# A change to a kernel

A Trainium2 kernel in Tile. Each change is traced through the code before it is run; then its result is given, and at the end why.

## The inputs

From the reference program:

~~~python
D_MODEL = 2048
BATCH = 1
SEQ = 512
DEPTH = 1
CHUNK = 64
D_MIX = D_MODEL
D_REC = D_MIX // 2
REC_BLOCKS = 8
REC_BLOCK_W = D_REC // REC_BLOCKS
CONV_W = 4
LRU_C = 8.0
D_ATT = D_MIX - D_REC
HEAD_DIM = 128
N_HEADS = D_ATT // HEAD_DIM
Q_BLOCK = 128
D_FF = -(-8 * D_MODEL // (3 * 256)) * 256
D_IN = 2 * D_REC + 3 * D_ATT + N_HEADS
EPS = 1e-6
kernel_name = "hymba_rglru_fox_adaln_block"
_drawn_inputs = setup_inputs
def setup_inputs(seed: int = 0) -> dict:
    key = jax.random.key(seed)
    ks = jax.random.split(key, 24)
    f32 = jnp.float32
    nrm = lambda k, shape, s: jax.random.normal(k, shape, f32) * s
    a0 = jax.random.uniform(ks[10], (DEPTH, D_REC), f32, 0.9, 0.999)
    return {
        'x': jax.random.normal(ks[0], (BATCH, SEQ, D_MODEL), f32),
        'c': jax.random.normal(ks[1], (BATCH, D_MODEL), f32),
        'w_ada': nrm(ks[2], (DEPTH, D_MODEL, 6 * D_MODEL), 0.5 * D_MODEL ** -0.5),
        'b_ada': nrm(ks[3], (DEPTH, 6 * D_MODEL), 0.02),
        'g_mix': 1.0 + nrm(ks[4], (DEPTH, D_MODEL), 0.02),
        'w_in': nrm(ks[5], (DEPTH, D_MODEL, D_IN), D_MODEL ** -0.5),
        'conv_w': nrm(ks[6], (DEPTH, CONV_W, D_REC), CONV_W ** -0.5),
        'conv_b': nrm(ks[7], (DEPTH, D_REC), 0.02),
        'w_gate_a': nrm(ks[8], (DEPTH, REC_BLOCKS, REC_BLOCK_W, REC_BLOCK_W), REC_BLOCK_W ** -0.5),
        'b_gate_a': nrm(ks[9], (DEPTH, D_REC), 0.02),
        'w_gate_x': nrm(ks[11], (DEPTH, REC_BLOCKS, REC_BLOCK_W, REC_BLOCK_W), REC_BLOCK_W ** -0.5),
        'b_gate_x': nrm(ks[12], (DEPTH, D_REC), 0.02),
        'lru_logit': jnp.log(a0) - jnp.log1p(-a0),
        'b_forget': 2.0 + nrm(ks[13], (DEPTH, N_HEADS), 0.5),
        'g_q': 1.0 + nrm(ks[14], (DEPTH, HEAD_DIM), 0.02),
        'g_k': 1.0 + nrm(ks[15], (DEPTH, HEAD_DIM), 0.02),
        'g_out_rec': 1.0 + nrm(ks[16], (DEPTH, D_REC), 0.02),
        'g_out_att': 1.0 + nrm(ks[17], (DEPTH, D_ATT), 0.02),
        'w_out': nrm(ks[18], (DEPTH, D_MIX, D_MODEL), D_MIX ** -0.5),
        'g_ffn': 1.0 + nrm(ks[19], (DEPTH, D_MODEL), 0.02),
        'w_up': nrm(ks[20], (DEPTH, D_MODEL, 2 * D_FF), D_MODEL ** -0.5),
        'w_down': nrm(ks[21], (DEPTH, D_FF, D_MODEL), D_FF ** -0.5),
    }
def setup_inputs(seed=0):
    import zlib
    import numpy as np
    out = dict(_drawn_inputs(seed))
    spreads = {}
    factors = {'g_mix': 8.0,
     'conv_b': 5.128,
     'b_gate_a': 25.655,
     'b_gate_x': 24.035,
     'g_q': 8.0,
     'g_k': 8.0,
     'g_out_rec': 25.243,
     'g_out_att': 24.831,
     'g_ffn': 8.0}
    for name, (base, spread) in spreads.items():
        noise = np.random.default_rng([zlib.crc32(name.encode()), seed]).standard_normal(out[name].shape)
        drawn = base * np.exp(spread * noise) if base else spread * noise
        out[name] = __import__('jax').numpy.asarray(drawn.astype(out[name].dtype))
    for name, factor in factors.items():
        out[name] = (out[name] * factor).astype(out[name].dtype)
    return out
~~~

## The kernel

This version passes the check below.

~~~python
from contextlib import ExitStack
import concourse.bass as bass
import concourse.tile as tile
from concourse import mybir
from concourse.masks import make_identity
from concourse._compat import with_exitstack
F32 = mybir.dt.float32
F32R = mybir.dt.float32r
AF = mybir.ActivationFunctionType
ALU = mybir.AluOpType
AX = mybir.AxisListType
P = 128
D = 2048
S = 512
KT = D // P
NT = S // P
D_REC = 1024
NB = 8
NH = 8
DFF = 5632
FT = DFF // P
EPS = 1e-6
LRU_C = 8.0
GELU_C = 0.044715
GELU_S = 0.7978845608028654
HEAD_DIM = 128
NEG = -1.0e30
SH1, SC1, GT1, SH2, SC2, GT2 = range(6)
V_BADA, V_GMIX, V_GFFN = 0, 96, 112
V_CW, V_CB, V_BA, V_BX, V_LAM, V_GREC, V_GATT, V_GQ, V_GK = 128, 160, 168, 176, 184, 192, 200, 208, 209
NVEC = 210
AHEAD = 2000
RAW = 2
LATE = -400
ADA_LATE = -300
SPILL_LATE = -900
POOL_ADA = (GT1, SC2, SH2)
PARTS = [8, 8, 8, 8, 8, 4]
def R(ap):
    return ap.bitcast(F32R)
@with_exitstack
def block_kernel(ctx, tc, xT, crow, adaT, vecs, bfr, w1, wyr, wqkv0, wqkv, wgate, wout, wup, wdown, outT):
    nc = tc.nc
    PSUM = bass.MemoryType.PSUM
    cp = ctx.enter_context(tc.tile_pool(name="cp", bufs=1))
    wp = ctx.enter_context(tc.tile_pool(name="wp", bufs=3))
    ap_ = ctx.enter_context(tc.tile_pool(name="ap", bufs=2))
    pgp = ctx.enter_context(tc.tile_pool(name="pgp", bufs=1))
    sp = ctx.enter_context(tc.tile_pool(name="sp", bufs=4))
    psa = ctx.enter_context(tc.tile_pool(name="psa", bufs=4, space=PSUM))
    psm = ctx.enter_context(tc.tile_pool(name="psm", bufs=4, space=PSUM))
    drp = ctx.enter_context(tc.tile_pool(name="drp", bufs=1, space=bass.MemoryType.DRAM))
    TAGS = {"h": 32, "b": 16, "c": 16, "d": 4}
    def page(name, tag, shape=None):
        return pgp.tile(shape or [P, S], F32, tag=tag, name=name, bufs=TAGS[tag])
    def acc(name):
        return psa.tile([P, S], F32, tag="acc", name=name)
    def misc(name):
        return psm.tile([P, S], F32, tag="misc", name=name, bufs=3)
    def rgp(name):
        return psm.tile([P, S], F32, tag="rg", name=name, bufs=1)
    def small(w, name, bufs=4):
        return sp.tile([P, w], F32, tag=f"s{w}_{bufs}", name=name, bufs=bufs)
    c_b = cp.tile([P, D], F32, name="c_b")
    for hf in range(2):
        cs = slice(hf * 1024, (hf + 1) * 1024)
        nc.sync.dma_start(out=c_b[:, cs], in_=crow[:, cs].broadcast_to([P, 1024]))
        nc.scalar.activation(c_b[:, cs], c_b[:, cs], AF.Silu)
    vec = cp.tile([P, NVEC], F32, name="vec")
    nc.sync.dma_start(out=vec, in_=vecs)
    ident = cp.tile([P, P], F32, name="ident")
    make_identity(nc, ident)
    ones = cp.tile([P, P], F32, name="ones")
    nc.gpsimd.memset(ones, 1.0)
    mhalf = cp.tile([P, 8], F32, name="mhalf")
    nc.gpsimd.memset(mhalf, -0.5)
    dmask = cp.tile([P, P], F32, name="dmask")
    nc.gpsimd.memset(dmask, 0.0)
    nc.gpsimd.affine_select(out=dmask, in_=dmask, pattern=[[-1, P]], compare_op=ALU.is_ge,
                            fill=NEG, base=0, channel_multiplier=1)
    triu = cp.tile([P, P], F32, name="triu")
    nc.gpsimd.affine_select(out=triu, in_=ones, pattern=[[1, P]], compare_op=ALU.is_ge,
                            fill=0.0, base=0, channel_multiplier=-1)
    bfb = cp.tile([P, NH], F32, name="bfb")
    nc.sync.dma_start(out=bfb, in_=bfr.broadcast_to([P, NH]))
    def vcol(base, i=0):
        return vec[:, base + i:base + i + 1]
    ada_acc = [cp.tile([P, 2, KT], F32, name=f"ada_acc{j}") for j in range(6)]
    mods = [cp.tile([P, KT], F32, name=f"mod{j}") for j in range(6)]
    def ada_block(j, i):
        for hf in range(2):
            t = ap_.tile([P, 1024], F32, tag="ada", name=f"ada{j}_{i}_{hf}")
            nc.sync.dma_start(out=t, in_=adaT[j * KT + i, :, hf * 1024:(hf + 1) * 1024])
            cs = c_b[:, hf * 1024:(hf + 1) * 1024]
            ac = ada_acc[j][:, hf, i:i + 1]
            if j in POOL_ADA and i % 3 == 2:
                nc.gpsimd.tensor_mul(t, t, cs)
                nc.scalar.activation(t, t, AF.Copy, accum_out=ac)
            else:
                nc.vector.scalar_tensor_tensor(out=t, in0=t, scalar=1.0, in1=cs, op0=ALU.mult, op1=ALU.mult, accum_out=ac)
    def ada_fast(j, i):
        for hf in range(2):
            cs = slice(hf * 1024, (hf + 1) * 1024)
            if hf:
                t = pgp.tile([P, 1024], F32, tag="qk", name=f"adf{j}_{i}", bufs=2)
            else:
                t = ap_.tile([P, 1024], F32, tag="ada", name=f"ada{j}_{i}")
            nc.sync.dma_start(out=t, in_=adaT[j * KT + i, :, cs])
            nc.vector.scalar_tensor_tensor(out=t, in0=t, scalar=1.0, in1=c_b[:, cs],
                                           op0=ALU.mult, op1=ALU.mult, accum_out=ada_acc[j][:, hf, i:i + 1])
    def ada_fin(j):
        nc.vector.tensor_add(mods[j], ada_acc[j][:, 0, :], ada_acc[j][:, 1, :])
        nc.vector.tensor_add(mods[j], mods[j], vec[:, V_BADA + j * KT:V_BADA + (j + 1) * KT])
    pending = []
    def ada_some(n):
        with tc.high_priority(offset=ADA_LATE):
            for _ in range(n):
                if pending:
                    pending.pop(0)()
    def queue_ada(j, fin=None):
        for i in range(KT):
            pending.append(lambda j=j, i=i: ada_block(j, i))
        last = pending.pop()
        def tail():
            last()
            ada_fin(j)
            if fin:
                fin()
        pending.append(tail)
    def split_to(src, name, tag):
        hi, lo = page(name + "h", tag), page(name + "l", tag)
        nc.scalar.activation(R(hi), src, AF.Copy)
        nc.vector.tensor_sub(R(lo), src, hi)
        return hi, lo
    def wsplit(raw_ap, n, name, eng=None):
        hi = wp.tile([P, 1024], F32, tag="whi", name=name + "h")
        lo = wp.tile([P, 1024], F32, tag="wlo", name=name + "l")
        nc.scalar.activation(R(hi[:, :n]), raw_ap, AF.Copy)
        (eng or nc.vector).tensor_sub(R(lo[:, :n]), raw_ap, hi[:, :n])
        return hi, lo
    def mm(ps, l, r, start, stop):
        nc.tensor.matmul(ps, lhsT=R(l), rhs=R(r), start=start, stop=stop)
    def stream(src, kts, width, name, pool_lo=False, raw_hook=None):
        for q in range(len(kts) // 4):
            with tc.high_priority(offset=AHEAD):
                raw = wp.tile([P, 2048], F32, tag="raw", name=f"{name}r{q}", bufs=RAW)
                nc.sync.dma_start(out=raw[:, :4 * width], in_=src[kts[q * 4] // 4])
            if raw_hook:
                raw_hook(q, raw)
            for hf in range(2):
                with tc.high_priority(offset=AHEAD):
                    hi, lo = wsplit(raw[:, hf * 2 * width:(hf + 1) * 2 * width], 2 * width, f"{name}{q}_{hf}",
                                    nc.gpsimd if pool_lo and hf else None)
                for k2 in range(2):
                    yield kts[q * 4 + hf * 2 + k2], hi[:, k2 * width:(k2 + 1) * width], lo[:, k2 * width:(k2 + 1) * width]
    def fm_group(src, kts, act, name, width=512, ps=None, hooks=None, **kw):
        nf = width // P
        if ps is None:
            ps = [acc(f"{name}p{f}") for f in range(nf)]
        for n, (kt, hi, lo) in enumerate(stream(src, kts, width, name, **kw)):
            ah, al = act[kt]
            for f in range(nf):
                fs = slice(f * P, (f + 1) * P)
                st, en = n == 0, n == len(kts) - 1
                mm(ps[f], hi[:, fs], ah, st, False)
                mm(ps[f], hi[:, fs], al, False, False)
                mm(ps[f], lo[:, fs], ah, False, en)
            for fn in hooks.get(n, ()) if hooks else ():
                fn()
        return ps
    def tm_group(src, act, name, width, hooks=None, **kw):
        ps = [acc(f"{name}p{t}") for t in range(NT)]
        for n, (kt, hi, lo) in enumerate(stream(src, list(range(KT)), width, name, **kw)):
            ah, al = act[kt]
            for t in range(NT):
                ts = slice(t * P, (t + 1) * P)
                st, en = n == 0, n == KT - 1
                mm(ps[t][:, :width], ah[:, ts], hi, st, False)
                mm(ps[t][:, :width], ah[:, ts], lo, False, False)
                mm(ps[t][:, :width], al[:, ts], hi, False, en)
            for fn in hooks.get(n, ()) if hooks else ():
                fn()
        return ps
    def rms_rstd(ssum, out, n):
        nc.gpsimd.tensor_scalar(out=out, in0=ssum, scalar1=1.0 / n, scalar2=EPS, op0=ALU.mult, op1=ALU.add)
        nc.gpsimd.tensor_tensor(out, out, mhalf[:, :out.shape[-1]], ALU.pow)
    def rstd_bcast(ssq, n, name):
        ps = rgp(name + "a")
        for t in range(NT):
            nc.tensor.matmul(ps[:, t:t + 1], lhsT=ssq[:, t * P:(t + 1) * P], rhs=ones[:, 0:1], start=True, stop=True)
        tok = small(NT, name + "t")
        nc.vector.tensor_copy(out=tok, in_=ps[:, :NT])
        rms_rstd(tok, tok, n)
        pb = rgp(name + "b")
        for t in range(NT):
            nc.tensor.matmul(pb[:, t * P:(t + 1) * P], lhsT=tok[:, t:t + 1].broadcast_to([P, P]), rhs=ident,
                             start=True, stop=True)
        out = cp.tile([P, S], F32, name=name, tag="rstd_b", bufs=2)
        nc.scalar.activation(out, pb, AF.Copy)
        return out
    def square_acc(ssq, src, first, name, tag):
        if first:
            nc.scalar.activation(ssq, src, AF.Square)
        else:
            sq = page(name, tag)
            nc.scalar.activation(sq, src, AF.Square)
            nc.gpsimd.tensor_add(ssq, ssq, sq)
    def log1p_exp(dst, z, w, name):
        e = small(w, name + "e", 2)
        s = small(w, name + "s", 2)
        q = small(w, name + "q", 2)
        nc.scalar.activation(e, z, AF.Abs)
        nc.scalar.activation(e, e, AF.Exp, scale=-1.0)
        nc.vector.tensor_scalar_add(s, e, 2.0)
        nc.vector.reciprocal(s, s)
        nc.vector.tensor_mul(s, s, e)
        nc.vector.tensor_mul(q, s, s)
        nc.vector.tensor_scalar(out=dst, in0=q, scalar1=2.0 / 15.0, scalar2=2.0 / 13.0, op0=ALU.mult, op1=ALU.add)
        for k in (11, 9, 7, 5, 3, 1):
            nc.vector.tensor_mul(dst, dst, q)
            nc.vector.tensor_scalar_add(dst, dst, 2.0 / k)
        nc.vector.tensor_mul(dst, dst, s)
    ssq_x = cp.tile([P, S], F32, name="ssq_x", tag="ssq", bufs=2)
    bg = cp.tile([P, KT], F32, name="bg")
    nc.vector.tensor_scalar_add(bg, vec[:, V_BADA + SC1 * KT:V_BADA + (SC1 + 1) * KT], 1.0)
    def load_x(kt, name):
        t = ap_.tile([P, S], F32, tag="x", name=f"{name}{kt}", bufs=2)
        nc.sync.dma_start(out=t, in_=xT[kt])
        return t
    A = []
    hp = []
    xs = []
    w1ps = [acc(f"w1p{f}") for f in range(4)] + [misc(f"w1p{f}") for f in range(4, 7)] + [rgp("w1p7")]
    for kt in range(KT):
        ada_fast(SC1, kt)
        xt = page(f"x{kt}", "b")
        nc.sync.dma_start(out=xt, in_=xT[kt])
        xs.append(xt)
        raws = [page(f"w1r{kt}_{i}", "d") for i in range(2)]
        for i in range(2):
            nc.sync.dma_start(out=raws[i], in_=w1[kt][:, i * 512:(i + 1) * 512])
        a = cp.tile([P, 1], F32, name=f"A{kt}")
        nc.vector.scalar_tensor_tensor(out=a, in0=ada_acc[SC1][:, 0, kt:kt + 1], scalar=ada_acc[SC1][:, 1, kt:kt + 1],
                                       in1=bg[:, kt:kt + 1], op0=ALU.add, op1=ALU.add)
        nc.vector.tensor_mul(a, a, vcol(V_GMIX, kt))
        A.append(a)
        h, l = page(f"hph{kt}", "h"), page(f"hpl{kt}", "h")
        nc.scalar.activation(R(h), xt, AF.Copy, scale=a)
        nc.vector.scalar_tensor_tensor(out=R(l), in0=xt, scalar=a, in1=h, op0=ALU.mult, op1=ALU.subtract)
        hp.append((h, l))
        wh = wp.tile([P, 1024], F32, tag="whi", name=f"w1h{kt}")
        wl = wp.tile([P, 1024], F32, tag="wlo", name=f"w1l{kt}")
        for i in range(2):
            cs = slice(i * 512, (i + 1) * 512)
            nc.scalar.activation(R(wh[:, cs]), raws[i], AF.Copy)
            nc.vector.tensor_sub(R(wl[:, cs]), raws[i], wh[:, cs])
        square_acc(ssq_x, xt, kt == 0, f"sqx{kt}", "c")
        for f in range(8):
            fs = slice(f * P, (f + 1) * P)
            mm(w1ps[f], wh[:, fs], h, kt == 0, False)
            mm(w1ps[f], wh[:, fs], l, False, False)
            mm(w1ps[f], wl[:, fs], h, False, kt == KT - 1)
    xr = []
    for f in range(8):
        t = page(f"xr{f}", "c")
        if f % 2:
            nc.vector.tensor_copy(out=t, in_=w1ps[f])
        else:
            nc.scalar.activation(t, w1ps[f], AF.Copy)
        xd = drp.tile([P, S], F32, name=f"xrd{f}")
        with tc.high_priority(offset=SPILL_LATE):
            nc.sync.dma_start(out=xd, in_=t)
        xr.append(xd)
    rstd_x = rstd_bcast(ssq_x, D, "rstd_x")
    hs_ = []
    sh1 = []
    def make_h(kt):
        s1 = cp.tile([P, 1], F32, name=f"sh1_{kt}")
        nc.vector.scalar_tensor_tensor(out=s1, in0=ada_acc[SH1][:, 0, kt:kt + 1], scalar=ada_acc[SH1][:, 1, kt:kt + 1],
                                       in1=vcol(V_BADA + SH1 * KT, kt), op0=ALU.add, op1=ALU.add)
        sh1.append(s1)
        t = xs[kt]
        nc.scalar.activation(t, t, AF.Copy, scale=A[kt])
        nc.gpsimd.tensor_mul(t, t, rstd_x)
        h, l = page(f"hh{kt}", "h"), page(f"hl{kt}", "h")
        nc.scalar.activation(R(h), t, AF.Identity, bias=s1)
        nc.vector.scalar_tensor_tensor(out=R(l), in0=t, scalar=s1, in1=h, op0=ALU.add, op1=ALU.subtract)
        hs_.append((h, l))
    def sh1_block(kt):
        ada_fast(SH1, kt)
        make_h(kt)
    hk0 = {}
    for kt in range(10):
        hk0.setdefault(kt * 8 // 5, []).append(lambda kt=kt: sh1_block(kt))
    yr0 = fm_group(wyr[0], list(range(KT)), hp, "yr0", hooks=hk0)
    yr = []
    for f in range(4):
        t = page(f"yr{f}", "c")
        nc.vector.tensor_mul(t, yr0[f], rstd_x)
        yd = drp.tile([P, S], F32, name=f"yrd{f}")
        with tc.high_priority(offset=SPILL_LATE):
            nc.sync.dma_start(out=yd, in_=t)
        yr.append(yd)
    queue_ada(GT1)
    queue_ada(SC2)
    queue_ada(SH2)
    queue_ada(GT2)
    def add(hooks, n, *fns):
        hooks.setdefault(n, []).extend(fns)
        return hooks
    def ada1():
        ada_some(1)
    cum = cp.tile([P, NT, NH], F32, name="cum")
    cum_d = drp.tile([NT * NH, P], F32, name="cum_d")
    y_att = [None] * NH
    ssq_att = None
    def forget(ps):
        z = cp.tile([P, NT * NH], F32, name="z")
        z3 = z.rearrange("p (t h) -> p t h", t=NT)
        for t in range(NT):
            nc.vector.tensor_add(z3[:, t, :], ps[t][:, 384:392], bfb)
        def rest():
            lf = cp.tile([P, NT * NH], F32, name="lf")
            log1p_exp(lf, z, NT * NH, "lf")
            nc.vector.scalar_tensor_tensor(out=lf, in0=z, scalar=0.0, in1=lf, op0=ALU.min, op1=ALU.subtract)
            pc = rgp("pc")
            nc.tensor.matmul(pc[:, 0:32], lhsT=triu, rhs=lf, start=True, stop=True)
            nc.tensor.matmul(pc[:, 32:64], lhsT=ones, rhs=lf, start=True, stop=True)
            tot = cp.tile([P, 2, 32], F32, name="tot")
            nc.vector.tensor_copy(out=tot.rearrange("p a b -> p (a b)"), in_=pc[:, 0:64])
            cumf = cum.rearrange("p t h -> p (t h)")
            nc.vector.tensor_copy(out=cumf[:, 0:8], in_=tot[:, 0, 0:8])
            run = tot[:, 1, 0:8]
            for t in range(1, NT):
                nc.vector.tensor_add(cumf[:, t * 8:(t + 1) * 8], tot[:, 0, t * 8:(t + 1) * 8], run)
                if t < NT - 1:
                    nc.vector.tensor_add(tot[:, 1, t * 8:(t + 1) * 8], tot[:, 1, t * 8:(t + 1) * 8], run)
                    run = tot[:, 1, t * 8:(t + 1) * 8]
            pt = rgp("pt")
            nc.tensor.transpose(out=pt[:32, :P], in_=cumf, identity=ident)
            ct = cp.tile([P, P], F32, name="ct")
            nc.vector.tensor_copy(out=ct[:32, :], in_=pt[:32, :P])
            nc.sync.dma_start(out=cum_d, in_=ct[:32, :])
        return rest
    cum_v = cum_d.rearrange("(t h) p -> h t p", h=NH)
    gqs = cp.tile([P, 1], F32, name="gqs")
    nc.vector.tensor_scalar_mul(gqs, vcol(V_GQ), HEAD_DIM ** -0.5)
    def head_evac(h, ps):
        qk = pgp.tile([P, NT, 2 * P], F32, tag="qk", name=f"qk{h}", bufs=2)
        vh = page(f"vh{h}", "d", [P, NT, P])
        vl = page(f"vl{h}", "d", [P, NT, P])
        for t in range(NT):
            if t % 2:
                nc.vector.tensor_copy(out=qk[:, t, :], in_=ps[t][:, 0:256])
            else:
                nc.scalar.activation(qk[:, t, :], ps[t][:, 0:256], AF.Copy)
            nc.scalar.activation(R(vh[:, t, :]), ps[t][:, 256:384], AF.Copy)
            nc.vector.tensor_sub(R(vl[:, t, :]), ps[t][:, 256:384], vh[:, t, :])
        return qk[:, :, 0:P], qk[:, :, P:2 * P], vh, vl
    def attention(h, q, k, vh, vl):
        st = {}
        def stats():
            ss = small(8, f"ss{h}")
            for a, z in ((0, q), (1, k)):
                sq = page(f"sq{h}_{a}", "b", [P, NT, P])
                nc.scalar.activation(sq, z, AF.Square)
                nc.vector.tensor_reduce(out=ss[:, 4 * a:4 * a + 4], in_=sq, axis=AX.X, op=ALU.add)
            rms_rstd(ss, ss, HEAD_DIM)
            for a, z in ((0, q), (1, k)):
                nc.vector.tensor_tensor(out=z, in0=z, in1=ss[:, 4 * a:4 * a + 4].unsqueeze(2).broadcast_to([P, NT, P]), op=ALU.mult)
        def qk_t():
            qkT = []
            for a, z, g in ((0, q, gqs), (1, k, vcol(V_GK))):
                pt = misc(f"qkt{h}_{a}")
                for t in range(NT):
                    nc.tensor.transpose(out=pt[:, t * P:(t + 1) * P], in_=z[:, t, :], identity=ident)
                hi, lo = page(f"qkh{h}_{a}", "b"), page(f"qkl{h}_{a}", "b")
                nc.scalar.activation(R(hi), pt, AF.Copy, scale=g)
                nc.vector.scalar_tensor_tensor(out=R(lo), in0=pt, scalar=g, in1=hi, op0=ALU.mult, op1=ALU.subtract)
                qkT.append((hi, lo))
            st["qk"] = qkT
            cb = ap_.tile([P, NT, P], F32, tag="cb", name=f"cb{h}", bufs=1)
            nc.sync.dma_start(out=cb, in_=cum_v[h:h + 1].broadcast_to([P, NT, P]))
            cbf = cb.rearrange("p t d -> p (t d)")
            st["p"] = []
            for b in range(NT):
                n = (b + 1) * P
                bs = slice(b * P, n)
                bt = page(f"bt{h}_{b}", "b")
                nc.scalar.activation(bt[:, :n], cbf[:, :n], AF.Identity, scale=-1.0, bias=cum[:, b, h:h + 1])
                nc.gpsimd.tensor_add(bt[:, bs], bt[:, bs], dmask)
                st["p"].append(bt)
        def score(b):
            (qh, ql), (kh, kl) = st["qk"]
            n = (b + 1) * P
            bs = slice(b * P, n)
            ps = misc(f"s{h}_{b}")
            mm(ps[:, :n], qh[:, bs], kh[:, :n], True, False)
            mm(ps[:, :n], qh[:, bs], kl[:, :n], False, False)
            mm(ps[:, :n], ql[:, bs], kh[:, :n], False, True)
            p = st["p"][b]
            nm, sm = small(1, f"nm{h}_{b}"), small(1, f"sm{h}_{b}")
            nc.vector.tensor_tensor_reduce(out=p[:, :n], in0=ps[:, :n], in1=p[:, :n], scale=-1.0, scalar=3.0e38,
                                           op0=ALU.add, op1=ALU.min, accum_out=nm)
            nc.scalar.activation(p[:, :n], p[:, :n], AF.Exp, scale=-1.0, bias=nm, accum_out=sm)
            nc.vector.reciprocal(sm, sm)
            nc.vector.tensor_scalar_mul(p[:, :n], p[:, :n], sm)
        def pt_(kb):
            pt = misc(f"pt{h}_{kb}")
            ks = slice(kb * P, (kb + 1) * P)
            for b in range(kb, NT):
                nc.tensor.transpose(out=pt[:, b * P:(b + 1) * P], in_=st["p"][b][:, ks], identity=ident)
            qs = slice(kb * P, S)
            hi, lo = page(f"pth{h}_{kb}", "b"), page(f"ptl{h}_{kb}", "b")
            nc.scalar.activation(R(hi[:, qs]), pt[:, qs], AF.Copy)
            nc.vector.tensor_sub(R(lo[:, qs]), pt[:, qs], hi[:, qs])
            st[kb] = (hi, lo)
        def pv(kb):
            if kb == 0:
                st["po"] = misc(f"po{h}")
            po = st["po"]
            hi, lo = st[kb]
            qs = slice(kb * P, S)
            mm(po[:, qs], vh[:, kb, :], hi[:, qs], kb == 0, False)
            mm(po[:, qs], vh[:, kb, :], lo[:, qs], False, False)
            mm(po[:, qs], vl[:, kb, :], hi[:, qs], False, kb == NT - 1)
            if kb == NT - 1:
                y = page(f"ya{h}", "b")
                nc.scalar.activation(y, po, AF.Copy)
                square_acc(ssq_att, y, h == 0, f"sqa{h}", "b")
                y_att[h] = drp.tile([P, S], F32, name=f"yad{h}")
                nc.sync.dma_start(out=y_att[h], in_=y)
        L = lambda f, *a: (lambda: f(*a))
        return [L(stats), L(qk_t), L(score, 0), L(score, 1), L(score, 2), L(score, 3),
                L(pt_, 0), L(pt_, 1), L(pv, 0), L(pt_, 2), L(pv, 1), L(pt_, 3), L(pv, 2), L(pv, 3)]
    spn = cp.tile([P, NB], F32, name="spn")
    zl = cp.tile([P, NB], F32, name="zl")
    hs = [None] * NB
    def gelu2(y, name, tag):
        w = page(name, tag)
        nc.gpsimd.tensor_mul(w, y, y)
        nc.vector.scalar_tensor_tensor(out=w, in0=w, scalar=1.0 / GELU_C, in1=y, op0=ALU.add, op1=ALU.mult)
        nc.scalar.activation(w, w, AF.Tanh, scale=GELU_C * GELU_S)
        nc.vector.scalar_tensor_tensor(out=w, in0=w, scalar=1.0, in1=y, op0=ALU.add, op1=ALU.mult)
        return w
    nc.vector.tensor_scalar_mul(zl, vec[:, V_LAM:V_LAM + NB], -1.0)
    def make_spn():
        log1p_exp(spn, zl, NB, "spn")
        nc.vector.scalar_tensor_tensor(out=spn, in0=zl, scalar=0.0, in1=spn, op0=ALU.max, op1=ALU.add)
        nc.vector.tensor_scalar_mul(spn, spn, -LRU_C)
    bin_ = cp.tile([P, 12], F32, name="bin")
    ba = []
    def bias_in(kt):
        if kt == 0:
            ba.extend(page(f"ba{j}", "c") for j in range(3))
        for j, sd in enumerate((w1[kt][:, :512], w1[kt][:, 512:],
                                wyr[0][kt // 4][:, (kt % 4) * 512:(kt % 4 + 1) * 512])):
            src = ap_.tile([P, S], F32, tag="x", name=f"bw{kt}_{j}", bufs=2)
            nc.sync.dma_start(out=src, in_=sd)
            s1 = sh1[kt]
            if kt == 0:
                nc.vector.tensor_scalar_mul(ba[j], src, s1)
            else:
                nc.vector.scalar_tensor_tensor(out=ba[j], in0=src, scalar=s1, in1=ba[j], op0=ALU.mult, op1=ALU.add)
    def bias_sum():
        ps = rgp("binp")
        for f in range(12):
            nc.tensor.matmul(ps[:, f:f + 1], lhsT=ba[f // 4][:, (f % 4) * P:(f % 4 + 1) * P], rhs=ones[:, 0:1],
                             start=True, stop=True)
        nc.vector.tensor_copy(out=bin_, in_=ps[:, :12])
    def rec_pair(ns):
        X, U, UH, UL, GP, RG, IG = {}, {}, {}, {}, {}, {}, {}
        def conv(n):
            x = page(f"xrl{n}", "c")
            nc.sync.dma_start(out=x, in_=xr[n])
            X[n] = x
            nc.gpsimd.tensor_mul(x, x, rstd_x)
            nc.scalar.activation(x, x, AF.Identity, bias=bin_[:, n:n + 1])
            u = page(f"u{n}", "c")
            nc.scalar.activation(u, x, AF.Identity, scale=vcol(V_CW, n * 4 + 3), bias=vcol(V_CB, n))
            for j in (1, 2, 3):
                nc.vector.scalar_tensor_tensor(out=u[:, j:], in0=x[:, :S - j], scalar=vcol(V_CW, n * 4 + 3 - j),
                                               in1=u[:, j:], op0=ALU.mult, op1=ALU.add)
            U[n] = u
            UH[n], UL[n] = split_to(u, f"u{n}", "c")
            gw = page(f"gw{n}", "c", [P, 256])
            nc.sync.dma_start(out=gw, in_=wgate[n])
            gpg = page(f"gpg{n}", "c")
            gh, gl = gpg[:, 0:256], gpg[:, 256:512]
            nc.scalar.activation(R(gh), gw, AF.Copy)
            nc.gpsimd.tensor_sub(R(gl), gw, gh)
            GP[n] = (gh, gl)
        def gate(n, a):
            gh, gl = GP[n]
            ps = rgp(f"gp{n}_{a}")
            cs = slice(a * P, (a + 1) * P)
            mm(ps, gh[:, cs], UH[n], True, False)
            mm(ps, gh[:, cs], UL[n], False, False)
            mm(ps, gl[:, cs], UH[n], False, True)
            g = page(f"g{n}_{a}", "c")
            nc.scalar.activation(g, ps, AF.Identity, bias=vcol(V_BA + a * NB, n))
            (RG, IG)[a][n] = g
        def gates():
            for n in ns:
                nc.scalar.activation(RG[n], RG[n], AF.Sigmoid)
            for n in ns:
                nc.scalar.activation(IG[n], IG[n], AF.Sigmoid)
            for n in ns:
                nc.scalar.activation(X[n], RG[n], AF.Tanh, scale=spn[:, n:n + 1])
            for n in ns:
                nc.scalar.activation(RG[n], RG[n], AF.Exp, scale=spn[:, n:n + 1])
            for n in ns:
                nc.gpsimd.tensor_mul(IG[n], IG[n], U[n])
            for n in ns:
                nc.vector.tensor_mul(U[n], RG[n], RG[n])
                nc.vector.scalar_tensor_tensor(out=X[n], in0=U[n], scalar=1.0, in1=X[n], op0=ALU.add, op1=ALU.mult)
        def scan():
            for n in ns:
                nc.scalar.activation(X[n], X[n], AF.Sqrt, scale=-1.0)
            for n in ns:
                nc.gpsimd.tensor_mul(IG[n], IG[n], X[n])
            for n in ns:
                nc.vector.tensor_tensor_scan(out=U[n], data0=RG[n], data1=IG[n], initial=0.0, op0=ALU.mult, op1=ALU.add)
                hs[n] = U[n]
        def finish():
            for n in ns:
                if n < 4:
                    yl = page(f"yrl{n}", "c")
                    nc.sync.dma_start(out=yl, in_=yr[n])
                    nc.scalar.activation(yl, yl, AF.Identity, bias=bin_[:, 8 + n:9 + n])
                    rec_out(n, gelu2(yl, f"ge{n}", "c"))
                else:
                    hs[n] = drp.tile([P, S], F32, name=f"hsd{n}")
                    nc.sync.dma_start(out=hs[n], in_=U[n])
        L = lambda f, *a: (lambda: f(*a))
        n0, n1 = ns
        return [L(conv, n0), L(conv, n1), L(gate, n0, 0), L(gate, n0, 1), L(gate, n1, 0), L(gate, n1, 1), L(gates), L(scan), L(finish)]
    ssq_att = cp.tile([P, S], F32, name="ssq_att", tag="ssq", bufs=2)
    ssq_rec = cp.tile([P, S], F32, name="ssq_rec", tag="ssq", bufs=2)
    def rec_out(n, g):
        y = hs[n]
        if n >= 4:
            y = page(f"hsl{n}", "c")
            nc.sync.dma_start(out=y, in_=hs[n])
        nc.vector.scalar_tensor_tensor(out=y, in0=g, scalar=0.5, in1=y, op0=ALU.mult, op1=ALU.mult)
        square_acc(ssq_rec, y, n == 0, f"sqr{n}", "c")
        if n < 4:
            hs[n] = drp.tile([P, S], F32, name=f"yrecd{n}")
            nc.sync.dma_start(out=hs[n], in_=y)
        else:
            hs[n] = y
    ATT_STEPS = (None, 4, 6, 6, 7, 7, 10, 11, 12, 12, 13, 13, 14, 15)
    LAST_STEPS = (None, 3, 5, 5, 6, 6, 8, 9, 10, 10, 11, 11, 12, 13)
    REC_STEPS = (6, 8, 12, 13, 14, 15)
    carry = []
    hk0 = {}
    for i in range(6):
        add(hk0, i * 2, lambda i=i: sh1_block(10 + i))
    ps = tm_group(wqkv0, hs_, "h0", 392, hooks=hk0)
    frest = None
    for h in range(NH):
        ev = head_evac(h, ps)
        if h == 0:
            frest = forget(ps)
            make_spn()
        att = attention(h, *ev)
        att[0]()
        hk = {}
        for n, f in zip((1, 3, 5), carry):
            add(hk, n, f)
        carry = []
        if h == 0:
            add(hk, 2, frest)
        for n, f in zip((ATT_STEPS if h < NH - 1 else LAST_STEPS)[1:], att[1:]):
            add(hk, n, f)
        if h < 2:
            for kt in range(8):
                add(hk, kt * 2, lambda kt=kt + 8 * h: bias_in(kt))
        if h == 2:
            add(hk, 1, bias_sum)
        if 3 <= h < 7:
            rp = rec_pair((2 * h - 6, 2 * h - 5))
            for n, f in zip(REC_STEPS, rp):
                add(hk, n, f)
            carry = rp[len(REC_STEPS):]
        if h >= 2:
            add(hk, 5, ada1)
            add(hk, 13, ada1)
        if h < NH - 1:
            ps = tm_group(wqkv[h], hs_, f"h{h + 1}", 384, hooks=hk)
    add(hk, 2, ada1)
    add(hk, 8, ada1)
    add(hk, 14, lambda: st_att.append(rstd_bcast(ssq_att, D - D_REC, "rstd_att")))
    st_att = []
    yr1 = fm_group(wyr[1], list(range(KT)), hs_, "yr1", hooks=hk)
    gy = []
    for f in range(4):
        g = page(f"gy{f}", "c")
        nc.scalar.activation(g, yr1[f], AF.Copy)
        gy.append(gelu2(g, f"ge{4 + f}", "c"))
    rstd_att = st_att[0]
    mix = [None] * KT
    def make_mix(kt, y, gbase, i, rb, tag):
        nc.vector.scalar_tensor_tensor(out=y, in0=y, scalar=vcol(gbase, i), in1=rb, op0=ALU.mult, op1=ALU.mult)
        mix[kt] = split_to(y, f"mx{kt}", tag)
    def reload(src, name):
        t = ap_.tile([P, S], F32, tag="x", name=name, bufs=2)
        nc.sync.dma_start(out=t, in_=src)
        return t
    for i in range(NH):
        make_mix(8 + i, reload(y_att[i], f"yal{i}"), V_GATT, i, rstd_att, "b")
    for f in range(4):
        rec_out(4 + f, gy[f])
    def mix_rec():
        rstd_rec = rstd_bcast(ssq_rec, D_REC, "rstd_rec")
        for i in range(NB):
            make_mix(i, reload(hs[i], f"hsr{i}") if i < 4 else hs[i], V_GREC, i, rstd_rec, "h")
    korder = list(range(8, 16)) + list(range(8))
    a2 = cp.tile([P, KT], F32, name="a2")
    hr = []
    a2_done = []
    def with_a2():
        if not a2_done:
            while len(pending) > KT:
                ada_some(1)
            nc.vector.scalar_tensor_tensor(out=a2, in0=mods[SC2], scalar=1.0, in1=vec[:, V_GFFN:V_GFFN + KT], op0=ALU.add, op1=ALU.mult)
            a2_done.append(1)
    def make_hr(kt):
        h, l = page(f"hrh{kt}", "h"), page(f"hrl{kt}", "h")
        s = a2[:, kt:kt + 1]
        nc.scalar.activation(R(h), x1[kt], AF.Copy, scale=s)
        nc.vector.scalar_tensor_tensor(out=R(l), in0=x1[kt], scalar=s, in1=h, op0=ALU.mult, op1=ALU.subtract)
        hr.append((h, l))
    ssq_1 = cp.tile([P, S], F32, name="ssq_1", tag="ssq", bufs=2)
    x1 = [None] * KT
    for g in range(4):
        hk = {}
        for n in range(8):
            add(hk, 2 * n + 1, ada1)
        if g == 0:
            add(hk, 4, mix_rec)
        ps = fm_group(wout[g], korder, mix, f"wo{g}", hooks=hk)
        for f in range(4):
            kt = g * 4 + f
            xt = load_x(kt, "x3_")
            t = page(f"x1_{kt}", "c")
            nc.vector.scalar_tensor_tensor(out=t, in0=ps[f], scalar=mods[GT1][:, kt:kt + 1], in1=xt, op0=ALU.mult, op1=ALU.add)
            square_acc(ssq_1, t, kt == 0, f"sq1_{kt}", "d")
            x1[kt] = t
            if g == 3:
                with_a2()
            if g == 3 and f == 0:
                for k2 in range(12):
                    make_hr(k2)
            if g == 3:
                make_hr(kt)
    h2 = []
    r1 = []
    def make_h2(kt):
        t = page(f"h2x{kt}", "d")
        nc.scalar.activation(t, x1[kt], AF.Copy, scale=a2[:, kt:kt + 1])
        nc.gpsimd.tensor_mul(t, t, r1[0])
        s2 = mods[SH2][:, kt:kt + 1]
        h, l = page(f"h2h{kt}", "h"), page(f"h2l{kt}", "h")
        nc.scalar.activation(R(h), t, AF.Identity, bias=s2)
        nc.vector.scalar_tensor_tensor(out=R(l), in0=t, scalar=s2, in1=h, op0=ALU.add, op1=ALU.subtract)
        h2.append((h, l))
    bu_acc = cp.tile([P, S], F32, name="bu_acc", tag="rstd_b", bufs=2)
    bup = cp.tile([P, 4], F32, name="bup")
    def up_bias(q, raw):
        for k in range(4):
            kt = q * 4 + k
            src = raw[:, k * 512:(k + 1) * 512]
            s2 = mods[SH2][:, kt:kt + 1]
            if kt == 0:
                nc.vector.tensor_scalar_mul(bu_acc, src, s2)
            else:
                nc.vector.scalar_tensor_tensor(out=bu_acc, in0=src, scalar=s2, in1=bu_acc, op0=ALU.mult, op1=ALU.add)
    def bank(i, f, name):
        return acc(name) if i % 2 == 0 else (misc(name) if f < 3 else rgp(name))
    f0 = 0
    gi = 0
    for pi, part in enumerate(PARTS):
        act = []
        for g in range(part // 2):
            hk = {}
            if gi < 4:
                for n in (3, 7, 11, 15):
                    add(hk, n, ada1)
            if gi == 0:
                add(hk, 3, lambda: r1.append(rstd_bcast(ssq_1, D, "rstd_1")))
                for kt in range(KT):
                    add(hk, max(kt, 4), lambda kt=kt: make_h2(kt))
            ps = fm_group(wup[gi], list(range(KT)), hr if gi == 0 else h2, f"up{gi}", hooks=hk,
                          raw_hook=up_bias if gi == 0 else None,
                          ps=[bank(gi, f, f"up{gi}p{f}") for f in range(4)])
            if gi == 0:
                pb = misc("bup_p")
                for f in range(4):
                    nc.tensor.matmul(pb[:, f:f + 1], lhsT=bu_acc[:, f * P:(f + 1) * P], rhs=ones[:, 0:1], start=True, stop=True)
                nc.vector.tensor_copy(out=bup, in_=pb[:, :4])
            for f in range(2):
                t = page(f"sg{gi}_{f}", "d")
                if gi == 0:
                    nc.vector.tensor_mul(t, ps[f], r1[0])
                    nc.scalar.activation(t, t, AF.Silu, bias=bup[:, f:f + 1])
                    t2 = page(f"su{gi}_{f}", "d")
                    nc.vector.tensor_mul(t2, ps[2 + f], r1[0])
                    nc.vector.scalar_tensor_tensor(out=t, in0=t2, scalar=bup[:, 2 + f:3 + f], in1=t, op0=ALU.add, op1=ALU.mult)
                else:
                    nc.scalar.activation(t, ps[f], AF.Silu)
                    nc.vector.tensor_mul(t, ps[2 + f], t)
                act.append(split_to(t, f"ac{gi}_{f}", "b"))
            gi += 1
        last = pi == len(PARTS) - 1
        assert not pending
        for g in range(4):
            src = wdown[g, f0 // 4:(f0 + part) // 4]
            ps = fm_group(src, list(range(part)), act, f"dn{pi}_{g}",
                          ps=[bank(gi + g, f, f"dn{pi}_{g}p{f}") for f in range(4)])
            for f in range(4):
                kt = g * 4 + f
                nc.vector.scalar_tensor_tensor(out=x1[kt], in0=ps[f], scalar=mods[GT2][:, kt:kt + 1], in1=x1[kt],
                                               op0=ALU.mult, op1=ALU.add)
                if last:
                    nc.sync.dma_start(out=outT[kt], in_=x1[kt])
        f0 += part
def _pieces(w):
    import numpy as np
    k, n = w.shape
    return np.ascontiguousarray(w.reshape(k // 512, 4, 128, n).transpose(0, 2, 1, 3)).reshape(k // 512, 128, 4 * n)
def kernel(**inputs):
    import numpy as np
    import concourse.bacc as _bacc
    from concourse.bass_utils import run_bass_kernel_spmd as _run
    g = {k: np.asarray(v) for k, v in inputs.items()}
    col = lambda v: v.reshape(-1, 128).T
    w_in = g["w_in"][0]
    w_out, w_up, w_down = g["w_out"][0], g["w_up"][0], g["w_down"][0]
    hcol = lambda h: [w_in[:, o + h * 128:o + (h + 1) * 128] for o in (2048, 3072, 4096)]
    arrays = {
        "xT": g["x"][0].T.reshape(16, 128, 512),
        "crow": g["c"].reshape(1, 2048),
        "adaT": g["w_ada"][0].T.reshape(96, 128, 2048),
        "vecs": np.concatenate([
            col(g["b_ada"][0]), col(g["g_mix"][0]), col(g["g_ffn"][0]),
            g["conv_w"][0].reshape(4, 8, 128).transpose(2, 1, 0).reshape(128, 32),
            col(g["conv_b"][0]), col(g["b_gate_a"][0]), col(g["b_gate_x"][0]), col(g["lru_logit"][0]),
            col(g["g_out_rec"][0]), col(g["g_out_att"][0]), col(g["g_q"][0]), col(g["g_k"][0])], axis=1),
        "bfr": g["b_forget"].reshape(1, 8),
        "w1": w_in[:, :1024].reshape(16, 128, 1024),
        "wyr": np.stack([_pieces(w_in[:, 1024 + i * 512:1536 + i * 512]) for i in range(2)]),
        "wqkv0": _pieces(np.concatenate(hcol(0) + [w_in[:, 5120:5128]], axis=1)),
        "wqkv": np.stack([_pieces(np.concatenate(hcol(h), axis=1)) for h in range(1, 8)]),
        "wgate": np.concatenate([g["w_gate_a"][0], g["w_gate_x"][0]], axis=2),
        "wout": np.stack([_pieces(w_out[:, i * 512:(i + 1) * 512]) for i in range(4)]),
        "wup": np.stack([_pieces(np.concatenate([w_up[:, i * 256:(i + 1) * 256],
                                                 w_up[:, 5632 + i * 256:5632 + (i + 1) * 256]], axis=1)) for i in range(22)]),
        "wdown": np.stack([_pieces(w_down[:, i * 512:(i + 1) * 512]) for i in range(4)]),
    }
    nc = _bacc.Bacc("TRN2", target_bir_lowering=False, num_devices=1, dynamic_dma_scratch_size=1024)
    ins, args = {}, []
    for name, a in arrays.items():
        a = np.ascontiguousarray(a)
        ins["in_" + name] = a
        args.append(nc.dram_tensor("in_" + name, a.shape, mybir.dt.from_np(a.dtype), kind="ExternalInput").ap())
    args.append(nc.dram_tensor("out_T", (16, 128, 512), F32, kind="ExternalOutput").ap())
    with tile.TileContext(nc) as tc:
        block_kernel(tc, *args)
    r = _run(nc, [ins], core_ids=[0])
    o = r.results[0]["out_T"]
    return np.ascontiguousarray(o.reshape(2048, 512).T).reshape(1, 512, 2048)
~~~

## The check

Each version is built for the chip and then run in the instruction-level simulator with its race detector on. The run must end, and the outputs must be finite and agree with the reference within bounds. A version can fail by a data race, a semaphore race, a deadlock, NaN or inf, wrong values, a read of memory that it has not written, or a refusal by the build. The simulator fills memory that was never written with NaN and refuses most reads of bytes that still belong to an earlier tile. Tile gives a tile its slot at its first write; tiles of one tag take their slots in the order in which the code first writes them, while other ready work may be reordered; a deadlock over slots is found when the kernel is built.

## Change 1, to the kernel above

~~~diff
--- before.py
+++ after.py
@@ -31,7 +31,9 @@
 NVEC = 210
 AHEAD = 2000
 RAW = 2
-LATE = -400
+EVAC = 2500
+MIX_STEPS = (12, 13, 14, 15)
+MIXREC = 6
 ADA_LATE = -300
 SPILL_LATE = -900
 POOL_ADA = (GT1, SC2, SH2)
@@ -62,16 +64,22 @@
     def small(w, name, bufs=4):
         return sp.tile([P, w], F32, tag=f"s{w}_{bufs}", name=name, bufs=bufs)
     c_b = cp.tile([P, D], F32, name="c_b")
-    for hf in range(2):
-        cs = slice(hf * 1024, (hf + 1) * 1024)
-        nc.sync.dma_start(out=c_b[:, cs], in_=crow[:, cs].broadcast_to([P, 1024]))
-        nc.scalar.activation(c_b[:, cs], c_b[:, cs], AF.Silu)
     vec = cp.tile([P, NVEC], F32, name="vec")
-    nc.sync.dma_start(out=vec, in_=vecs)
+    with tc.high_priority(offset=100000):
+        cr = pgp.tile([P, D // 2], F32, tag="qk", name="cr0", bufs=2), pgp.tile([P, D // 2], F32, tag="qk", name="cr1", bufs=2)
+        for hf in range(2):
+            nc.sync.dma_start(out=cr[hf][:1, :], in_=crow[:, hf * 1024:(hf + 1) * 1024])
+        one = cp.tile([P, P], F32, name="ones")
+        nc.vector.memset(one, 1.0)
+        for q in range(4):
+            cs = slice(q * 512, (q + 1) * 512)
+            pc = acc(f"cps{q}")
+            nc.tensor.matmul(pc, lhsT=one[:1, :], rhs=cr[q // 2][:1, (q % 2) * 512:(q % 2 + 1) * 512], start=True, stop=True)
+            nc.scalar.activation(c_b[:, cs], pc, AF.Silu)
+        nc.sync.dma_start(out=vec, in_=vecs)
     ident = cp.tile([P, P], F32, name="ident")
     make_identity(nc, ident)
-    ones = cp.tile([P, P], F32, name="ones")
-    nc.gpsimd.memset(ones, 1.0)
+    ones = one
     mhalf = cp.tile([P, 8], F32, name="mhalf")
     nc.gpsimd.memset(mhalf, -0.5)
     dmask = cp.tile([P, P], F32, name="dmask")
@@ -181,16 +189,22 @@
             for fn in hooks.get(n, ()) if hooks else ():
                 fn()
         return ps
-    def rms_rstd(ssum, out, n):
+    def rms_rstd(ssum, out, n, inv=None):
         nc.gpsimd.tensor_scalar(out=out, in0=ssum, scalar1=1.0 / n, scalar2=EPS, op0=ALU.mult, op1=ALU.add)
+        if inv is not None:
+            nc.gpsimd.tensor_copy(out=inv, in_=out)
         nc.gpsimd.tensor_tensor(out, out, mhalf[:, :out.shape[-1]], ALU.pow)
-    def rstd_bcast(ssq, n, name):
+        if inv is not None:
+            nc.gpsimd.tensor_mul(inv, inv, out)
+    def rstd_bcast(ssq, n, name, inv=None, times=None):
         ps = rgp(name + "a")
         for t in range(NT):
             nc.tensor.matmul(ps[:, t:t + 1], lhsT=ssq[:, t * P:(t + 1) * P], rhs=ones[:, 0:1], start=True, stop=True)
         tok = small(NT, name + "t")
         nc.vector.tensor_copy(out=tok, in_=ps[:, :NT])
-        rms_rstd(tok, tok, n)
+        rms_rstd(tok, tok, n, inv)
+        if times is not None:
+            nc.gpsimd.tensor_mul(tok, tok, times)
         pb = rgp(name + "b")
         for t in range(NT):
             nc.tensor.matmul(pb[:, t * P:(t + 1) * P], lhsT=tok[:, t:t + 1].broadcast_to([P, P]), rhs=ident,
@@ -231,7 +245,7 @@
     hp = []
     xs = []
     w1ps = [acc(f"w1p{f}") for f in range(4)] + [misc(f"w1p{f}") for f in range(4, 7)] + [rgp("w1p7")]
-    for kt in range(KT):
+    def w1_loads(kt):
         ada_fast(SC1, kt)
         xt = page(f"x{kt}", "b")
         nc.sync.dma_start(out=xt, in_=xT[kt])
@@ -239,6 +253,13 @@
         raws = [page(f"w1r{kt}_{i}", "d") for i in range(2)]
         for i in range(2):
             nc.sync.dma_start(out=raws[i], in_=w1[kt][:, i * 512:(i + 1) * 512])
+        return xt, raws
+    for kt in range(KT):
+        if kt < 2:
+            with tc.high_priority(offset=90000):
+                xt, raws = w1_loads(kt)
+        else:
+            xt, raws = w1_loads(kt)
         a = cp.tile([P, 1], F32, name=f"A{kt}")
         nc.vector.scalar_tensor_tensor(out=a, in0=ada_acc[SC1][:, 0, kt:kt + 1], scalar=ada_acc[SC1][:, 1, kt:kt + 1],
                                        in1=bg[:, kt:kt + 1], op0=ALU.add, op1=ALU.add)
@@ -428,8 +449,11 @@
                 y = page(f"ya{h}", "b")
                 nc.scalar.activation(y, po, AF.Copy)
                 square_acc(ssq_att, y, h == 0, f"sqa{h}", "b")
-                y_att[h] = drp.tile([P, S], F32, name=f"yad{h}")
-                nc.sync.dma_start(out=y_att[h], in_=y)
+                if h == NH - 1:
+                    y_att[h] = y
+                else:
+                    y_att[h] = drp.tile([P, S], F32, name=f"yad{h}")
+                    nc.sync.dma_start(out=y_att[h], in_=y)
         L = lambda f, *a: (lambda: f(*a))
         return [L(stats), L(qk_t), L(score, 0), L(score, 1), L(score, 2), L(score, 3),
                 L(pt_, 0), L(pt_, 1), L(pv, 0), L(pt_, 2), L(pv, 1), L(pt_, 3), L(pv, 2), L(pv, 3)]
@@ -559,7 +583,8 @@
     ps = tm_group(wqkv0, hs_, "h0", 392, hooks=hk0)
     frest = None
     for h in range(NH):
-        ev = head_evac(h, ps)
+        with tc.high_priority(offset=EVAC):
+            ev = head_evac(h, ps)
         if h == 0:
             frest = forget(ps)
             make_spn()
@@ -590,31 +615,46 @@
             ps = tm_group(wqkv[h], hs_, f"h{h + 1}", 384, hooks=hk)
     add(hk, 2, ada1)
     add(hk, 8, ada1)
-    add(hk, 14, lambda: st_att.append(rstd_bcast(ssq_att, D - D_REC, "rstd_att")))
-    st_att = []
-    yr1 = fm_group(wyr[1], list(range(KT)), hs_, "yr1", hooks=hk)
-    gy = []
-    for f in range(4):
-        g = page(f"gy{f}", "c")
-        nc.scalar.activation(g, yr1[f], AF.Copy)
-        gy.append(gelu2(g, f"ge{4 + f}", "c"))
-    rstd_att = st_att[0]
+    att_rms = cp.tile([P, NT], F32, name="att_rms")
     mix = [None] * KT
-    def make_mix(kt, y, gbase, i, rb, tag):
-        nc.vector.scalar_tensor_tensor(out=y, in0=y, scalar=vcol(gbase, i), in1=rb, op0=ALU.mult, op1=ALU.mult)
-        mix[kt] = split_to(y, f"mx{kt}", tag)
     def reload(src, name):
         t = ap_.tile([P, S], F32, tag="x", name=name, bufs=2)
         nc.sync.dma_start(out=t, in_=src)
         return t
-    for i in range(NH):
-        make_mix(8 + i, reload(y_att[i], f"yal{i}"), V_GATT, i, rstd_att, "b")
+    def mix_att(i):
+        y = reload(y_att[i], f"yal{i}") if i < NH - 1 else y_att[i]
+        h, l = page(f"mx{8 + i}h", "b"), page(f"mx{8 + i}l", "b")
+        g = vcol(V_GATT, i)
+        nc.scalar.activation(R(h), y, AF.Copy, scale=g)
+        nc.vector.scalar_tensor_tensor(out=R(l), in0=y, scalar=g, in1=h, op0=ALU.mult, op1=ALU.subtract)
+        mix[8 + i] = (h, l)
+    for i in range(4):
+        add(hk, MIX_STEPS[i], lambda i=i: mix_att(i))
+    yr1 = fm_group(wyr[1], list(range(KT)), hs_, "yr1", hooks=hk)
+    for i in range(4, NH):
+        mix_att(i)
+    gy = []
+    for f in range(4):
+        g, w = page(f"gy{f}", "c"), page(f"ge{4 + f}", "c")
+        nc.scalar.activation(w, yr1[f], AF.Square)
+        nc.vector.tensor_copy(out=g, in_=yr1[f])
+        nc.vector.scalar_tensor_tensor(out=w, in0=w, scalar=1.0 / GELU_C, in1=g, op0=ALU.add, op1=ALU.mult)
+        nc.scalar.activation(w, w, AF.Tanh, scale=GELU_C * GELU_S)
+        nc.vector.scalar_tensor_tensor(out=w, in0=w, scalar=1.0, in1=g, op0=ALU.add, op1=ALU.mult)
+        gy.append(w)
     for f in range(4):
         rec_out(4 + f, gy[f])
+    st_att = []
+    def rstd_a():
+        st_att.append(rstd_bcast(ssq_att, D - D_REC, "rstd_att", inv=att_rms))
     def mix_rec():
-        rstd_rec = rstd_bcast(ssq_rec, D_REC, "rstd_rec")
+        ratio = rstd_bcast(ssq_rec, D_REC, "ratio", times=att_rms)
         for i in range(NB):
-            make_mix(i, reload(hs[i], f"hsr{i}") if i < 4 else hs[i], V_GREC, i, rstd_rec, "h")
+            y = reload(hs[i], f"hsr{i}") if i < 4 else hs[i]
+            nc.vector.scalar_tensor_tensor(out=y, in0=y, scalar=vcol(V_GREC, i), in1=ratio, op0=ALU.mult, op1=ALU.mult)
+            mix[i] = split_to(y, f"mx{i}", "h")
+    def bank(i, f, name):
+        return acc(name) if i % 2 == 0 else (misc(name) if f < 3 else rgp(name))
     korder = list(range(8, 16)) + list(range(8))
     a2 = cp.tile([P, KT], F32, name="a2")
     hr = []
@@ -638,13 +678,16 @@
         for n in range(8):
             add(hk, 2 * n + 1, ada1)
         if g == 0:
-            add(hk, 4, mix_rec)
-        ps = fm_group(wout[g], korder, mix, f"wo{g}", hooks=hk)
+            add(hk, 2, rstd_a)
+            add(hk, MIXREC, mix_rec)
+        ps = fm_group(wout[g], korder, mix, f"wo{g}", hooks=hk, ps=[bank(g, f, f"wo{g}p{f}") for f in range(4)])
         for f in range(4):
             kt = g * 4 + f
             xt = load_x(kt, "x3_")
             t = page(f"x1_{kt}", "c")
-            nc.vector.scalar_tensor_tensor(out=t, in0=ps[f], scalar=mods[GT1][:, kt:kt + 1], in1=xt, op0=ALU.mult, op1=ALU.add)
+            nc.scalar.activation(t, ps[f], AF.Copy, scale=mods[GT1][:, kt:kt + 1])
+            nc.vector.tensor_mul(t, t, st_att[0])
+            nc.gpsimd.tensor_add(t, t, xt)
             square_acc(ssq_1, t, kt == 0, f"sq1_{kt}", "d")
             x1[kt] = t
             if g == 3:
@@ -676,8 +719,6 @@
                 nc.vector.tensor_scalar_mul(bu_acc, src, s2)
             else:
                 nc.vector.scalar_tensor_tensor(out=bu_acc, in0=src, scalar=s2, in1=bu_acc, op0=ALU.mult, op1=ALU.add)
-    def bank(i, f, name):
-        return acc(name) if i % 2 == 0 else (misc(name) if f < 3 else rgp(name))
     f0 = 0
     gi = 0
     for pi, part in enumerate(PARTS):
~~~

### Trace

1. The diff, hunk by hunk.
 - Constants: `LATE` goes; `EVAC`, `MIX_STEPS` and `MIXREC` come.
 - Prologue: `c_b` now comes from `cr` (tag "qk"), a K=1 matmul into `cps0..3` (tag "acc") and Silu. `ones` is written by a vector memset.
 - `rms_rstd` and `rstd_bcast` gain `inv` and `times`.
 - `w1_loads` is split out, with trips 0 and 1 at high priority.
 - `ya7` (tag "b") is no longer spilled to DRAM.
 - `head_evac` runs under `EVAC`.
 - The mixer prep becomes `mix_att`, hooked at steps 12 to 15 of `yr1`, then called for 4..7. The GELU for `gy` is inlined.
 - `mix_rec` uses `ratio`; `wout` groups alternate banks; the x1 evacuation multiplies by `st_att[0]`.
 - `bank` moves earlier.

2. Prologue. `cr[hf][:1, :]` receives 1024 floats on partition 0; the matmul reads `cr[q // 2][:1, (q % 2) * 512:...]`. For q=0 that is cr0[0:512], for q=3 it is cr1[512:1024]. Both operands start at partition 0, the output is 512 fp32 and so one bank, and `start=True` sets the first flag. Only written partitions are read. `ones = one` gives the old name to a full [P, P] memset of 1.0, so later `ones[:, 0:1]` readers are served.

3. Slots in the prologue. "acc" has 4 slots: `cps0..3` come first in write order, then `w1p0..3`, each after a Silu frees its bank. "qk" has 2 slots: cr0 and cr1, then `adf1_0`, which waits for the q=0 and q=1 matmuls. Nothing in the matmuls waits on `adf`. With kt 0 and 1 loaded early, tag "d" holds w1r0_0, w1r0_1, w1r1_0 and w1r1_1, exactly 4; kt=2 waits for the splits of kt=0, which need no later tile. These close.

4. Arithmetic of the deferred norm. With `inv`, out = m = ssq/1024 + EPS is copied, out becomes m^-0.5, and `inv` = m · m^-0.5 = sqrt(m). `ratio` is rstd_rec · sqrt(m_att). The attention half goes in unnormalised, the recurrent half carries `ratio`, and `nc.vector.tensor_mul(t, t, st_att[0])` multiplies by rstd_att per token column. The product is rstd_att·att + rstd_rec·rec. GT1 is a per-partition scale and commutes. The algebra is right; Pool touches only SBUF there (`tok`, `att_rms`, `t`, `xt`), which agrees with the Trainium skill's PSUM page that GpSimd cannot access PSUM.

5. Tag "rstd_b", 2 slots. rstd_x is last read in `conv` of head 6's pair. rstd_att takes the second slot and lives to the end of x1. `ratio` takes rstd_x's slot and ends with `mix_rec`. Then `bu_acc` is first written at `up_bias` q=0 and takes ratio's slot; `rstd_1` takes rstd_att's after x1_15. No wait goes backwards. Tag "ssq": ssq_1 needs the slot of ssq_att, freed by `rstd_a` at step 2 of g=0, before the first x1. Closed.

6. PSUM in `wout`. g=0 and g=2 use "acc"; g=1 and g=3 use three "misc" and one "rg". The hooks `rstd_a` and `mix_rec` use "rg" during g=0, ahead of g=1's `wo1p3`. The `ada1` hooks use no PSUM. `rstd_1a` in the up projection needs "rg" after `wo3p3` is evacuated, which comes earlier in code. The banks are ordered.

7. Tag "b" has `"b": 16` slots of [P, 512]. Can the pages that must be alive together exceed 16? Head 7's list by `LAST_STEPS`: `pv(2)` at 12, `pv(3)` at 13. Those hooks are added before `MIX_STEPS`, so at 12 `mix_att(0)` follows `pv(2)`, and at 13 `mix_att(1)` follows `pv(3)`, which writes `ya7` and `sqa7`.

8. The first trip, i=0: `page(f"mx{8 + i}h", "b"), page(f"mx{8 + i}l", "b")` takes 2 slots; `y` comes from `reload`, tag "x". Head 7's older pages (qkh/qkl, bt, pth/ptl) still drain in `pv(3)`, which is earlier in code, so these are waits on earlier work. i=3 at step 15: 8 mix pages plus `ya7` are held, 9 in all. `sqa7` ends with its Pool add.

9. After `yr1`, i=4, 5 and 6 bring mx12..mx14: 14 mix pages plus `ya7` makes 15. The last trip, i=7, has `y = y_att[7]`, which is the tile `ya7` itself because of `if h == NH - 1: y_att[h] = y`. `nc.scalar.activation(R(h), y, ...)` writes `mx15h`, the 16th slot. Then `scalar_tensor_tensor(out=R(l), in0=y, ...)` makes the first write of `mx15l` and needs a 17th.

10. Can any of the 16 be freed first? `ya7`: its last reader is the very instruction that wants the slot, so it is released only after it. `mx15h` is also an input of that instruction and then feeds `wout`. mx8..mx14 are read by every `fm_group(wout[g], korder, ...)` for g=0..3, so their release waits for the g=3 matmuls.

11. Could g=3 run ahead of `mx15l`, through reordering? g=3 takes its banks from "misc" and "rg", held by g=1, whose evacuation needs g=1's full contraction. `korder` puts kt 15 at n=7, and `al` of `act[15]` is `mx15l`. Likewise g=2's "acc" waits for g=0, which needs `mx15l`. So no order of ready work reaches the releases: `mx15l` waits for g=3, g=3 for g=1, g=1 for `mx15l`.

12. The former code held 16 here exactly: all eight `y` came through `reload` on tag "x", and mx8..mx15 filled 16 slots. The extra live page is `ya7`. No other allocation rescues it: `mx0..7` of `mix_rec` use tag "h".

13. The remaining places, briefly. `head_evac` under `EVAC` takes "d" slots in code order: heads h and h+1 use 4, and head h's `pv(3)` hooks precede evacuation of h+1. The `gy` block reads `yr1[f]` by ScalarE then VectorE; same-bank pairs are ordered by Tile. Values stay finite: the unnormalised attention output is an average of v.

14. Weighing. Numerics, PSUM banks and the early loads hold up. The one fault is the 17 live pages on a 16-slot tag, certain on every schedule since it rests on a cycle through `mx15l`. The slot cycle is met at build, before any simulation. The forecast is a deadlock over tag "b".

Verdict before the run: it deadlocks (chance of passing: 4 in 100).

### Result

The version deadlocked.

~~~text
DeadlockException: Deadlock detected!
Tile mx15l_5556 (needed by I-5558, InstTensorScalarPtr from kernel.py::629) is waiting for a slot of tag 'b' of pool 'pgp' (bufs=16); all of that tag's slots are held by mx10h_5515, mx10l_5516, mx11h_5533, mx11l_5534, mx12h_5539, mx12l_5540, mx13h_5545, mx13l_5546, mx14h_5551, mx14l_5552, mx15h_5555, mx8h_5461, mx8l_5462, mx9h_5493, mx9l_5494, ya7_5480.
Tile wo03_0h_5918 (needed by I-5920, InstActivation from kernel.py::146) is waiting for a slot of tag 'whi' of pool 'wp' (bufs=3); all of that tag's slots are held by wo01_1h_5745, wo02_0h_5846, wo02_1h_5882.
Tile wo1r1_6096 (needed by I-6097, InstDMACopy from kernel.py::155) is waiting for a slot of tag 'raw' of pool 'wp' (bufs=2); all of that tag's slots are held by wo0r3_5916, wo1r0_6026.
Tile x3_2_6004 (needed by I-6005, InstDMACopy from kernel.py::242) is waiting for a slot of tag 'x' of pool 'ap' (bufs=2); all of that tag's slots are held by x3_0_5988, x3_1_5995.
If the tiles on a line above must be live at the same time, raise bufs= for their tag or give some of them another tag.
  line 809, in kernel: with tile.TileContext(nc) as tc:
~~~

## Trying a fix

Steps 9 to 11 found it: `mx15l`, needed by I-5558 at kernel.py::629, is the seventeenth page for bufs=16, behind fifteen `mx` pages and `ya7`. The repair must move at least one page; `mx15` can use "h", whose `hs_` pages end with `yr1`.

~~~diff
--- before.py
+++ after.py
@@ -624,5 +624,6 @@
     def mix_att(i):
         y = reload(y_att[i], f"yal{i}") if i < NH - 1 else y_att[i]
-        h, l = page(f"mx{8 + i}h", "b"), page(f"mx{8 + i}l", "b")
+        tag = "b" if i < NH - 1 else "h"
+        h, l = page(f"mx{8 + i}h", tag), page(f"mx{8 + i}l", tag)
         g = vcol(V_GATT, i)
         nc.scalar.activation(R(h), y, AF.Copy, scale=g)
~~~

Tag "b" now peaks at fourteen mix pages plus `ya7`, 15 of 16. Tag "h" holds 18 of 32 during `wout`: two for `mx15` and sixteen for `mx0` to `mx7`. The later `hr` pages wait only for `wout` matmuls that stand earlier in the code. No SBUF is added. The other waits in the message follow from `mx15l`. The remaining risk is a hidden fault in the reordered prologue or the deferred norm. Chance of passing: 89 in 100.

The patched version passed the check.

The run confirms the patch, though not on a chip. It cures the fault and keeps the whole change. Two claims are too strong. "The repair must move at least one page" is false: spilling `ya7` again also serves. "Tag "b" now peaks" at 15 holds for the mixer preparation only: `x0` to `x15` fill all 16 slots earlier. It gives up spare "h" slots.

## Why change 1 failed

Once all slots of a tag are taken, a new tile gets one only when an earlier tile of that tag is released, and a tile is released only after its last use. An instruction therefore cannot make the first write of a new tile in the slot of another tile that it reads. The rule follows from the way Tile gives slots at first write. Before the change every attention output came back through `reload` on tag "x", so the mix pages filled "b" exactly.

On a chip. The build stops while the instructions are being ordered, so no program exists and nothing reaches a chip.

The trace in hindsight. Step 8 is false in part, though the verdict does not rest on it. `mix_att(0)` is hooked at 12 and `pv(3)` at 13, so for i=0 `pv(3)` is later in code, not earlier. Nor do `qkh`/`qkl` and the `bt` pages drain there: the former are last read in `score(3)` at step 6, the latter in `pt_(3)` at step 11, and of these pages `pv(3)` reads only the last `pth`/`ptl` pair.

Steps 9 to 11 decided it and hold. Step 11 closed the escape through reordering. Step 12 correctly named `reload` on tag "x" as the former protection. Its remark that no other allocation rescues the count holds only for the code as changed: tag "h" had room for `mx15`, because the `hs_` pages are last read in `yr1`.

The patched version keeps the deferred norm, the K=1 broadcast, the early loads and the alternating banks. It passed with all of them in place, which agrees with the conclusions of steps 2 to 6 and 13, though no run tested any of them alone. No second fault showed.

To carry over. When a change keeps a tile on chip instead of spilling and reloading it through another tag, recount that tag's live tiles at every point up to the kept tile's last read, including an output first written by the instruction that makes that read.
